# A change to a kernel

A Trainium2 kernel in raw Bass. Each change is traced through the code before it is run; then its result is given, and at the end why.

## The inputs

From the reference program:

~~~python
D_MODEL = 1024
BATCH = 1
SEQ = 512
DEPTH = 1
RET_HEADS = 4
RET_DK = 64
RET_DV = 128
RET_CHUNK = 128
DSA_HEADS = 8
DSA_KV_HEADS = 2
DSA_HD = 64
IDX_HEADS = 8
IDX_HD = 64
TOPK_MAX = 256
Q_BLOCK = 128
N_EXPERTS = 32
TOP_K = 4
D_EXPERT = D_MODEL
SWIGLU_LIMIT = 7.0
SWIGLU_ALPHA = 1.702
MOE_BLOCK = 128
EPS = 1e-6
RET_W = RET_HEADS * RET_DV
DSA_W = DSA_HEADS * DSA_HD
MIX_W = RET_W + DSA_W
IN_SPLITS = (RET_HEADS * RET_DK,
             RET_HEADS * RET_DK,
             RET_W,
             RET_W,
             DSA_HEADS * DSA_HD,
             DSA_KV_HEADS * DSA_HD,
             DSA_KV_HEADS * DSA_HD,
             IDX_HEADS * IDX_HD,
             IDX_HD,
             IDX_HEADS)
IN_COLS = sum(IN_SPLITS)
kernel_name = 'hybrid_retention_dsa_moe_layer'
_drawn_inputs = setup_inputs
def setup_inputs(seed: int = 0) -> dict:
    key = jax.random.key(seed)
    ks = jax.random.split(key, 16)
    f32 = jnp.float32
    def nrm(k, shape, scale):
        return jax.random.normal(k, shape, f32) * scale
    return {
        'x': nrm(ks[0], (BATCH, SEQ, D_MODEL), 1.0),
        'c': nrm(ks[1], (BATCH, D_MODEL), 1.0),
        'ada_w': nrm(ks[2], (DEPTH, D_MODEL, 6 * D_MODEL), 0.5 * D_MODEL ** -0.5),
        'ada_b': nrm(ks[3], (DEPTH, 6 * D_MODEL), 0.02),
        'norm1_g': 1.0 + nrm(ks[4], (DEPTH, D_MODEL), 0.02),
        'w_in': nrm(ks[5], (DEPTH, D_MODEL, IN_COLS), D_MODEL ** -0.5),
        'mix_scale': 1.0 + nrm(ks[6], (DEPTH, MIX_W), 0.02),
        'w_o': nrm(ks[7], (DEPTH, MIX_W, D_MODEL), MIX_W ** -0.5),
        'norm2_g': 1.0 + nrm(ks[8], (DEPTH, D_MODEL), 0.02),
        'router_w': nrm(ks[9], (DEPTH, D_MODEL, N_EXPERTS), D_MODEL ** -0.5),
        'router_b': nrm(ks[10], (DEPTH, N_EXPERTS), 0.01),
        'w_gu': nrm(ks[11], (DEPTH, N_EXPERTS, D_MODEL, 2 * D_EXPERT), D_MODEL ** -0.5),
        'b_gu': nrm(ks[12], (DEPTH, N_EXPERTS, 2 * D_EXPERT), 0.01),
        'w_down': nrm(ks[13], (DEPTH, N_EXPERTS, D_EXPERT, D_MODEL), D_EXPERT ** -0.5),
        'b_down': nrm(ks[14], (DEPTH, N_EXPERTS, D_MODEL), 0.01),
        'final_g': 1.0 + nrm(ks[15], (D_MODEL,), 0.02),
    }
def setup_inputs(seed=0):
    import zlib
    import numpy as np
    out = dict(_drawn_inputs(seed))
    spreads = {}
    factors = {'norm1_g': 3.105,
     'mix_scale': 6.937,
     'norm2_g': 11.527,
     'router_b': 21.462,
     'b_gu': 43.538,
     'b_down': 180.167,
     'final_g': 22.802}
    for name, (base, spread) in spreads.items():
        noise = np.random.default_rng([zlib.crc32(name.encode()), seed]).standard_normal(out[name].shape)
        drawn = base * np.exp(spread * noise) if base else spread * noise
        out[name] = __import__('jax').numpy.asarray(drawn.astype(out[name].dtype))
    for name, factor in factors.items():
        out[name] = (out[name] * factor).astype(out[name].dtype)
    return out
~~~

## The kernel

This version passes the check below. Parts that the changes do not touch are left out, as marked.

~~~python
import math
from contextlib import ExitStack
import numpy as np
import concourse.bass as bass
from concourse import mybir
ALU = mybir.AluOpType
ACT = mybir.ActivationFunctionType
AX = mybir.AxisListType
F32 = mybir.dt.float32
F32R = mybir.dt.float32r
BF16 = mybir.dt.bfloat16
I32 = mybir.dt.int32
U32 = mybir.dt.uint32
P = 128
D = 1024
S = 512
T = S // P
# ... lines 18 to 23 left out
E = 32
K = 4
# ... lines 26 to 37 left out
SLOT = 2048
SLOTS = 6
RING = 12
# ... lines 41 to 43 left out
GU, DN = 8, 4
CHUNKS = GU + DN
PARTS = 4
HALF = SLOT // 2
AHEAD = 4
# ... lines 49 to 51 left out
A_IQ = A_IK + 1
# ... lines 53 to 67 left out
AFTER_MIX = ["o00", "o01", "o10", "o11", "o20", "l0", "o21", "l1", "c0", "o30", "l2", "c1", "o31", "c2", "l3", "c3"]
SMALL = [name for name in AFTER_MIX if name[0] != "o"]
D_ = {name: D_WO + n for n, name in enumerate(AFTER_MIX)}
W_HALVES = 24
KEY_COLS = HD + IH
def parts_through(h):
    return max(h, 1)
PAIRS = [(q, 4 + (q ^ 1)) for q in range(4)]
STEPS = 4 * T
SUM_BANKS = [2, 4, 6, 0]
TURN_LAG, VALUE_LAG = 2, 3
OUT_UNITS = [(t, n, two) for t in range(T) for n in range(4) for two in range(2)]
# ... lines 80 to 86 stand in the diff
LOAD_RANK = [ORDER[:p].count("H") if m == "H" else N_WIDE + ORDER[:p].count("L") for p, m in enumerate(ORDER)]
def wide(i):
    return i >= E or ORDER[i] == "H"
def chunk_wide(n):
    i, c = divmod(n + DN, CHUNKS)
    if n < GU:
# ... lines 93 to 107 left out
def build(nc, x, c, ada_w, ada_b, norm1_g, w_in, mix_scale, w_o, norm2_g, router_w, router_b,
# ... lines 109 to 112 left out
    w_gu, b_gu, w_down, b_down = w_gu[0], b_gu[0], w_down[0], b_down[0]
# ... lines 114 to 117 left out
    b_rows_dram = nc.dram_tensor("b_rows_parts", (4, E, 256), F32, kind="Internal").ap()
    gate_dram = nc.dram_tensor("gate_rows", (S * K, 1), F32, kind="Internal").ap()
    ctx = ExitStack()
    with ctx:
        def sb(name, shape, dt=F32):
            return ctx.enter_context(nc.sbuf_tensor(name, shape, dt))
        def sem(name):
            return ctx.enter_context(nc.semaphore(name))
        banks = ctx.enter_context(nc.psum_tensor("bank", [P, 4096], F32))
        bank = [banks[:, 512 * i:512 * i + 512] for i in range(8)]
        ring = sb("ring", [P, SLOTS * SLOT])
        xs = sb("xs", [P, T, D])
# ... lines 130 to 132 left out
        def view(at, *dims):
            n = int(np.prod(dims))
            assert at + n <= AREA, (at, dims)
            v = area[:, at:at + n]
            if len(dims) == 2:
                v = v.rearrange("p (a b) -> p a b", a=dims[0])
            if len(dims) == 3:
                v = v.rearrange("p (a b c) -> p a b c", a=dims[0], b=dims[1])
            return v
# ... lines 142 to 180 left out
        uc = view(11264, D)
        ys = view(12288, D)
        upper = view(15360, 512)
        last_upper = view(13824, 512)
# ... lines 185 to 187 left out
        beyond = view(15888, NARROW)
        sg = view(13312, D)
        act = view(17408, D)
        g2_row = view(9216, D)
# ... lines 192 to 198 stand in the diff
        dist = sb("dist", [P, S])
        future = sb("future", [P, S])
        iota_p = dist[:, 0:P]
        after = dist[:, P:2 * P]
# ... lines 203 to 253 left out
        with ExitStack() as first:
            h_lo = first.enter_context(nc.sbuf_tensor("h_lo", [P, KD, S], F32R))
            h_hi = first.enter_context(nc.sbuf_tensor("h_hi", [P, KD, S], F32R))
            beyond_h = -(-nc.sbuf_base // 32) * 32
        ring_more = sb("ring_more", [P, 2 * SLOT])
        b_raw = bias_parts[:, 0:512]
        b_part = bias_parts[:, 768:768 + 3 * 256].bitcast(BF16).rearrange("p (j n) -> p j n", j=3)
        with ExitStack() as second:
# ... lines 262 to 275 stand in the diff
        gate_rows = routes[:, 640:768]
        hotC = routes[:, 512:640].rearrange("p (n e) -> p n e", e=E)
        hot32 = routes[:, 1024:1152].rearrange("p (t e) -> p t e", e=E)
        gate, gate_last = future[:, 65:66], future[:, 67:68]
# ... lines 280 to 287 left out
        landed = [sem(f"landed{i}") for i in range(SLOTS)]
        raw_in = [sem(f"raw_in{i}") for i in range(RING)]
        hi_ready, lo_ready, chunk_used = sem("hi_ready"), sem("lo_ready"), sem("chunk_used")
        bias_used, upper_moved, order_consts = sem("bias_used"), sem("upper_moved"), sem("order_consts")
# ... lines 292 to 333 left out
        b_rows_stored, b_rows_in = sem("b_rows_stored"), sem("b_rows_in")
        one_hot_cleared = sem("one_hot_cleared")
        b_down_in, b_down_ready, gate_of_ready = sem("b_down_in"), sem("b_down_ready"), sem("gate_of_ready")
        rows_left, gate_t_full, gate_t_ready = sem("rows_left"), sem("gate_t_full"), sem("gate_t_ready")
        sum_full, rows_added = sem("sum_full"), sem("rows_added")
        xt_full, xt_taken, at_full = sem("xt_full"), sem("xt_taken"), sem("at_full")
        ahi_ready, alo_ready = sem("ahi_ready"), sem("alo_ready")
        up_ready, glu_ready, act_ready, y_ready = sem("up_ready"), sem("glu_ready"), sem("act_ready"), sem("y_ready")
# ... lines 342 to 361 left out
        def raw(s):
            return chunk_raw[s][:]
# ... lines 364 to 383 left out
        class Opening:
            def __init__(self, i):
                self.i, self.n0 = i, CHUNKS * i
            def at(self, c):
                return self.n0 + c
            def raw_slot(self, c):
                return c
            def landed(self, c):
                return raw_in[c], self.i * 16 + 16
        class Later:
            def __init__(self, i):
                self.i = i
            def at(self, c):
                return self.i * CHUNKS + (c - DN)
            def raw_slot(self, c):
                return (c - DN) % RING
            def landed(self, c):
                return raw_in[self.raw_slot(c)], self.i * 16 + (16 if c >= DN else 0)
        def rows_of(t):
            rows = ring[:, t * K * D:(t + 1) * K * D] if t < T - 1 else ring_more[:]
# ... lines 404 to 414 left out
        def _(sp):
# ... lines 416 to 420 left out
            for t in range(T):
                sp.dma_start(xs[:, t, :], x[t * P:(t + 1) * P, :]).then_inc(x_in[t], 16)
            def load(n, dst, src):
                sp.dma_start(dst, src).then_inc(landed[n % SLOTS], 16)
# ... lines 425 to 436 left out
            def w_in_load(i, n):
                if i == 0:
                    load(n, wcols(n, KEY_COLS), win[:, :, 2816:2888])
                elif i in (4, 5):
                    d = wcols(n)
                    for a in range(2):
                        for b in range(2):
# ... lines 444 to 446 left out
                            if (a, b) == (1, 1):
                                q.then_inc(landed[n % SLOTS], 16)
# ... lines 449 to 467 left out
            def gu_chunk(period, c, e):
                s = period.raw_slot(c)
                sp.dma_start(raw(s), w_gu[e, c * P:(c + 1) * P, :]).then_inc(raw_in[s], 16)
            def down_chunk(period, c, q, e):
                s = period.raw_slot(c)
                src = w_down[e, 2 * q * P:(2 * q + 2) * P, :].rearrange("(p k) n -> p k n", k=2)
                sp.dma_start(raw(s).rearrange("p (k n) -> p k n", k=2), src).then_inc(raw_in[s], 16)
            def raw_free(period, c):
                sp.wait_ge(chunk_used, period.at(c) - (RING - 1))
            def up_bias(i, e):
                if not isinstance(i, int) or i >= E:
                    sp.wait_ge(bias_used, i)
                elif i > 1:
                    sp.wait_ge(bias_used, i - 1)
                bias_g = bias_of(i)
                for g in range(4):
                    sp.dma_start(bias_g[32 * g:32 * g + 3, :],
                                 bias_g_dram[g, e, :, :]).then_inc(bias_landed(i)[0], 16)
# ... lines 486 to 518 left out
            def down_chunks(i, e_before):
                period = Later(i)
                for q in range(DN):
                    raw_free(period, GU + q)
                    down_chunk(period, GU + q, q, e_before)
            def closing(i, e_before):
                period = Later(i)
# ... lines 526 to 550 stand in the diff
                opening(E, e_first)
                with sp.Fori(E + 1, ITEMS) as i:
                    e = sp.value_load(over_i[0:1, bass.ds(i - E, 1)], min_val=0, max_val=E - 1)
                    e_before = sp.value_load(over_i[0:1, bass.ds(i - (E + 1), 1)], min_val=0, max_val=E - 1)
                    gate_up_chunks(i, e)
                    down_chunks(i, e_before)
# ... lines 557 to 566 stand in the diff
                sp.dma_start(xs[:, t, :], sum_dram[t * P:(t + 1) * P, :]).then_inc(y_in[t], 16)
            for n in range(2 * T):
                t, cols = n // 2, half_cols(n)
                sp.wait_ge(out_ready, n + 1)
                sp.dma_start(out[t * P:(t + 1) * P, cols], xs[:, t, cols]).then_inc(out_done, 16)
            sp.wait_ge(out_done, 16 * 2 * T)
        @block.gpsimd
        def _(pool):
# ... lines 575 to 654 left out
            for t in range(T):
# ... lines 656 to 658 left out
                pool.dma_start(sum_dram[t * P:(t + 1) * P, :],
                               xs[:, t, :]).then_inc(first_half_stored if t < 2 else sum_stored, 16)
# ... lines 661 to 670 left out
            for g in range(4):
                rows = slice(32 * g, 32 * g + 32)
# ... lines 673 to 675 left out
            pool.dma_start(b_rows_dram.rearrange("g e n -> (g e) n"), b_down_cols).then_inc(b_rows_stored, 16)
# ... lines 677 to 694 left out
            def add_rows(i, before, rows, early=False):
                if not early:
                    pool.wait_ge(y_ready, i + 1)
# ... lines 698 to 700 left out
                if early:
                    pool.wait_ge(y_ready, i + 1)
                pool.wait_ge(aidx_ready, 1)
                pool.indirect_dma_start(out=sum_dram,
                                        out_offset=bass.IndirectOffsetOnAxis(ap=aidx[:, 0:1], axis=0),
                                        in_=rows, in_offset=None, bounds_check=last_token, oob_is_err=False,
                                        compute_op=ALU.add).then_inc(scattered, 16)
# ... lines 708 to 723 left out
            def closing(i):
                store(i, slice(i - 1, i))
                pool.wait_ge(scattered, i * 16)
# ... lines 727 to 751 left out
        def _(a):
# ... lines 753 to 757 left out
            def copy(dst, src, scale=1.0):
                return nc.scalar.activation(dst, src, ACT.Copy, scale=scale)
# ... lines 760 to 803 left out
            copy(ikT[0:HD, :], abank(A_IK)[0:HD, :]).then_inc(key_copied, 1)
            copy(iwT, abank(A_IK)[HD:KEY_COLS, :]).then_inc(act_taken, 1)
# ... lines 806 to 834 left out
            def rows_out_of_bank(half):
                a.wait_ge(rest_used, KD * (half + 1))
                copy(mrow[:, half, :], bank[7][:]).then_inc(mrow_ready, 1)
# ... lines 838 to 861 left out
            for h in range(RH):
# ... lines 863 to 867 left out
                copy(ro[:, :, h, :], b[:].rearrange("p (t e) -> p t e", t=T)).then_inc(ro_taken, 1)
# ... lines 869 to 887 left out
            def normal(t):
# ... lines 889 to 893 left out
                copy(xn2[:, t, :], xs[:, t, :], ri[:, t:t + 1]).then_inc(xn2_ready, 1)
# ... lines 895 to 910 left out
            def hi(period, c):
                n = period.at(c)
                a.wait_ge(*period.landed(c))
                if not isinstance(n, int) or n >= MAIN_CHUNKS:
                    a.wait_ge(chunk_used, n - (PARTS - 1))
                elif splits_before(n) >= PARTS:
                    a.wait_ge(chunk_used, SPLIT_CHUNKS[splits_before(n) - PARTS] + 1)
                copy(e_hi[:, c % PARTS, :], raw(period.raw_slot(c))).then_inc(hi_ready, 1)
# ... lines 919 to 928 left out
            def x_parts(i):
                for half in range(2):
                    a.wait_ge(xt_full, i * 2 + (half + 1))
                    for q in range(4):
                        k = 4 * half + q
                        last = affine(xgT[:, k, :], bank[6 + half][:, q * P:(q + 1) * P], a2[:, k:k + 1],
                                      modB[:, k:k + 1])
                    last.then_inc(xt_taken, 1)
                    if isinstance(i, int) and not wide(i):
                        continue
                    a.wait_ge(xt_taken, i * 2 + (half + 1))
                    copy(x_hi[:, 4 * half:4 * half + 4, :], xgT[:, 4 * half:4 * half + 4, :]).then_inc(xhi_ready, 1)
            def act_parts(i):
                for half in range(2):
                    a.wait_ge(at_full, i * 2 + (half - 1))
                    if isinstance(i, int) and not wide(i - 1):
                        copy(actT[:, 2 * half:2 * half + 2, :],
                             bank[6 + half][:, 0:256].rearrange("p (k n) -> p k n", k=2)).then_inc(ahi_ready, 1)
                        continue
                    copy(act_hi[:, 4 * half:4 * half + 4, :],
                         bank[6 + half].rearrange("p (k n) -> p k n", k=4)).then_inc(ahi_ready, 1)
            def glu(i, full):
                a.wait_ge(chunk_used, full)
                w = 512 if isinstance(i, int) and not wide(i) else 1024
                nc.scalar.activation(sg[:, 0:w], banks[:, 0:w], ACT.Gelu_apprx_sigmoid).then_inc(glu_ready, 1)
            def upper_rows(i):
                if not wide(i - 1):
                    a.wait_ge(chunk_used, Later(i).at(CHUNKS))
                    copy(upper[0:NARROW, :], bank[4][NARROW:P, :]).then_inc(upper_moved, 1)
            def first_opening():
# ... lines 959 to 971 left out
                a.wait_ge(chunk_used, period.at(GU))
                copy(x_hi[:, 0:4, :], xgT[:, 0:4, :]).then_inc(xhi_ready, 1)
                glu(0, period.at(GU))
                copy(x_hi[:, 4:8, :], xgT[:, 4:8, :]).then_inc(xhi_ready, 1)
# ... lines 976 to 985 left out
            def steady(i):
                period, after = Later(i), Later(i + 1)
                act_parts(i)
                for c in range(PARTS, CHUNKS):
                    hi(period, c)
                glu(i, period.at(GU))
# ... lines 992 to 997 stand in the diff
                if wide(i):
                    for c in range(PARTS, GU):
                        hi(period, c)
                early = GU if not wide(i - 1) else CHUNKS if wide(i) else GU + 2
# ... lines 1002 to 1020 stand in the diff
            hi(Opening(0), 2)
            a.wait_ge(bias_stored, 16)
            hi(Opening(0), 3)
            x_parts(0)
            a.wait_ge(gate_diff, 1)
            nc.scalar.activation(gates[:], dgate[:], ACT.Exp).then_inc(gate_exp, 1)
# ... lines 1027 to 1037 stand in the diff
                x_parts(E)
                for c in range(PARTS):
                    hi(Opening(E), c)
                opening(E)
                with a.Fori(E + 1, ITEMS) as i:
                    steady(i)
                closing(ITEMS)
            nc.scalar.activation(nmax[:, 0, 0:1], epsc[:], ACT.Sqrt)
            for t in range(T):
                a.wait_ge(rows_added, t + 1)
# ... lines 1048 to 1051 left out
        def _(pe):
# ... lines 1053 to 1062 left out
            def have(n):
                pe.wait_ge(landed[n % SLOTS], 16 * (n // SLOTS + 1))
            pe.wait_ge(consts_ready, 1)
            pe.wait_ge(small_in, 16 * 5)
            pe.transpose(abank(A_VEC)[:, 0:72], vec_in, ident[0:72, 0:72]).then_inc(act_full, 1)
# ... lines 1068 to 1114 left out
            def by_feature(j, h, width=P, steps=range(KD)):
# ... lines 1116 to 1125 left out
                rows = slice(P if A_IQ <= j < A_IQ + 4 else 0, S)
# ... lines 1127 to 1171 left out
            def by_token(o, h, t):
                pair, rows = slice(h % AHEAD, h % AHEAD + 2), slice(t * P, (t + 1) * P)
# ... lines 1174 to 1391 left out
            def table_turned():
                pe.wait_ge(table_in, 1)
                pe.transpose(bank[5][:, 0:P], tabT, ident[:]).then_inc(table_full, 1)
# ... lines 1395 to 1417 left out
            def x_turn(i, half):
                for q in range(4):
# ... lines 1420 to 1429 stand in the diff
                if isinstance(i, int) and not wide(i - 1):
                    turn_narrow(half)
                    return
                pairs = act.rearrange("p (q f k) -> p q k f", q=DN, k=2)
                for q in range(4):
                    mm = pe.transpose(bank[6 + half][:, q * P:(q + 1) * P], pairs[:, 2 * half + q // 2, q % 2, :],
                                      ident[:])
                mm.then_inc(at_full, 1)
            def gate_up(period):
# ... lines 1439 to 1448 left out
                for b in range(4):
                    rows = slice(32 * b, 32 * b + 3)
                    mm = pe.matmul(bank[b][:], ones_b[rows, :], bias_g[rows, :], start=True, stop=False)
                mm.then_inc(bias_used, 1)
                for c in range(GU):
# ... lines 1454 to 1464 left out
                    for b in range(4):
                        lo = chunk_lo[period.raw_slot(c)][:, b * 512:b * 512 + 512]
                        mm = pe.matmul(bank[b][:], x_hi[:, c, :], lo, start=False, stop=(c == GU - 1))
                    mm.then_inc(chunk_used, 1)
                    if i is 0:
                        beside_first(c)
                    if i is 1 and c == 0:
# ... lines 1472 to 1478 stand in the diff
                pe.wait_ge(up_ready, i)
                pe.wait_ge(glu_ready, i)
                bias_g = bias_of(i)
                for g in range(4):
                    rows, half = slice(32 * g, 32 * g + 3), slice(NARROW * (g % 2), NARROW * (g % 2) + NARROW)
                    mm = pe.matmul(bank[g // 2][half, :], ones_b[rows, 0:NARROW], bias_g[rows, :], start=True,
# ... lines 1485 to 1492 stand in the diff
                                       start=False, stop=(c == GU - 1))
                    mm.then_inc(chunk_used, 1)
            def down_narrow(period, c0, out, turned, between=None):
                i = period.i
                pe.wait_ge(y_ready, i)
                pe.wait_ge(ahi_ready, i * 2)
                for n in range(DN):
                    pe.wait_ge(*period.landed(c0 + n))
                    w = raw(period.raw_slot(c0 + n))
                    for k in range(2):
                        left = turned[:, 2 * (n % 2) + k, NARROW * (n // 2):NARROW * (n // 2) + NARROW]
                        for q in range(2):
                            mm = pe.matmul(out[NARROW * q:NARROW * q + NARROW, :], left,
                                           w[:, k * D + q * 512:k * D + q * 512 + 512],
                                           start=(n == 0 and k == 0), stop=(n == DN - 1 and k == 1))
                    mm.then_inc(chunk_used, 1)
                    if between is not None and n == 2:
                        between()
            def down(period, c0, between=None):
                i = period.i
                if isinstance(i, int) and not wide(i - 1):
                    down_narrow(period, c0, bank[4], actT, between)
                    return
                pe.wait_ge(y_ready, i)
                pe.wait_ge(alo_ready, wides_before(i) * 2)
                for n in range(DN):
                    c = c0 + n
                    pe.wait_ge(hi_ready, splits_before(period.at(c)) + 1)
                    for k in range(2):
                        kk = 2 * n + k
                        for q in range(2):
                            cols = slice(k * D + q * 512, k * D + q * 512 + 512)
                            hi = e_hi[:, c % PARTS, cols]
                            pe.matmul(bank[4 + q][:], act_hi[:, kk, :], hi, start=(kk == 0), stop=False)
                            pe.matmul(bank[4 + q][:], act_lo[:, kk, :], hi, start=False, stop=False)
                    pe.wait_ge(lo_ready, splits_before(period.at(c)) + 1)
                    for k in range(2):
                        kk = 2 * n + k
                        for q in range(2):
                            cols = slice(k * D + q * 512, k * D + q * 512 + 512)
                            lo = chunk_lo[period.raw_slot(c)][:, cols]
                            mm = pe.matmul(bank[4 + q][:], act_hi[:, kk, :], lo, start=False, stop=(kk == KD - 1))
                    mm.then_inc(chunk_used, 1)
                    if between is not None and n == 2:
# ... lines 1537 to 1543 stand in the diff
                    for _ in range(8):
                        pe.matmul(bank[5][:], zeros[:, 0:P], zeros[:], start=True, stop=True)
                    return
# ... lines 1547 to 1550 left out
            def turned_taken(i, half):
                if isinstance(i, int) and not wide(i - 1):
                    pe.wait_ge(ahi_ready, i * 2 + (half - 1))
                else:
                    pe.wait_ge(alo_ready, wides_before(i - 1) * 2 + (half + 1))
            def steady(i):
                period = Later(i)
                if i is not 1:
                    pe.wait_ge(act_ready, i)
                    act_turn(i, 0)
                    act_turn(i, 1)
                if isinstance(i, int) and not wide(i):
                    gate_up_narrow(period)
                else:
                    gate_up(period)
                pe.wait_ge(gathered, i * 16 + 16)
                for half in range(2):
# ... lines 1568 to 1585 stand in the diff
                act_turn(i, 1)
                down(Later(i), 0)
            for _ in range(14):
                pe.matmul(bank[0][:], zeros[:, 0:P], zeros[:], start=True, stop=True)
            opening(0)
            pe.wait_ge(tables_ready, 1)
            steady(1)
            for i in range(2, E - 1):
# ... lines 1594 to 1603 stand in the diff
                pe.wait_ge(y_ready, E + 1)
                opening(E)
                with pe.Fori(E + 1, ITEMS) as i:
# ... lines 1607 to 1622 stand in the diff
                    mm = pe.matmul(bank[SUM_BANKS[t] + half][:], one_hot[:, t, :],
                                   ys_last[:, half * 512:half * 512 + 512], start=False, stop=True)
                mm.then_inc(sum_full, 1)
# ... lines 1626 to 1632 stand in the diff
            steps = [0]
            def done(ins):
                steps[0] += 1
                ins.then_inc(dve_step, 1)
                v.wait_ge(dve_step, steps[0])
            tt, ts, stt = nc.vector.tensor_tensor, nc.vector.tensor_scalar, nc.vector.scalar_tensor_tensor
            v.wait_ge(csig_ready, 1)
            tt(sc_c[:], cs[:], csig[:], ALU.mult).then_inc(silu_ready, 1)
# ... lines 1641 to 1657 left out
            for k in range(KD):
                if k == 2:
                    w_lo_part(2)
                if k < H_DVE:
                    v.wait_ge(act_taken, A_HT + k + 1)
                    ts(h_whole[k], hbank(k)[:], a1[:, k:k + 1], modA[:, k:k + 1], ALU.mult,
                       ALU.add).then_inc(h_copied, 1)
# ... lines 1665 to 1667 left out
                tt(h_lo[:, k, :], h_whole[k], h_hi[:, k, :].bitcast(F32), ALU.subtract).then_inc(h_lo_ready, 1)
            for h in range(3, 10):
                w_lo_part(h)
            for n in range(3 * IH):
# ... lines 1672 to 1675 left out
                stt(out=o, in0=rel[:, n % 3, 0:w], scalar=iw[:, t, h:h + 1],
                    in1=future[:, S - w:S] if h == 0 else o, op0=ALU.mult, op1=ALU.add).then_inc(rel_added, 1)
# ... lines 1678 to 1682 left out
            def x_rest_half(i, half):
                v.wait_ge(xhi_ready, wides_before(i) * 2 + (half + 1))
                at = slice(4 * half, 4 * half + 4)
                tt(x_lo[:, at, :], xgT[:, at, :], x_hi[:, at, :].bitcast(F32), ALU.subtract).then_inc(xlo_ready, 1)
# ... lines 1687 to 1689 left out
            def act_rest(i):
                for half in range(2):
                    v.wait_ge(ahi_ready, i * 2 + (half - 1))
# ... lines 1693 to 1713 left out
            for t in range(T):
                v.wait_ge(rgsig_ready, t + 1)
                tt(rgs[:, t, :], dbank(D_RG + t)[:], rsig[:, t, :], ALU.mult).then_inc(dve_taken, 1)
            def gate_rows():
                v.wait_ge(g_bias_in, 64)
                v.wait_ge(mrow_ready, 3)
                for half in range(2):
                    at = slice(64 * half, 64 * half + 64)
                    tt(g_vals[at, :], mrow[at, half, :], g_vals[at, :], ALU.add).then_inc(g_ready, 1)
# ... lines 1723 to 1755 left out
            def residual(t, q):
# ... lines 1757 to 1759 left out
                tt(tmp, dbank(j)[:], g_row[:, q * 512:(q + 1) * 512], ALU.mult).then_inc(dve_taken, 1)
                v.wait_ge(dve_taken, j + 1)
                tt(o, o, tmp, ALU.add).then_inc(x2_ready, 1)
# ... lines 1763 to 1774 left out
            def mix_columns(t, first, b, taken):
                tt(hT[:, first:first + 4, t * P:(t + 1) * P], b.rearrange("p (k n) -> p k n", n=P),
                   vecT[:, 64 + first:68 + first].unsqueeze(2).broadcast_to((P, 4, P)), ALU.mult).then_inc(taken, 1)
# ... lines 1778 to 1816 left out
            def choose(t):
                j = D_[f"l{t}"]
                v.wait_ge(dve_full, j + 1)
                tt(lgt[:, t, :], dbank(j)[:, 0:E], rb[:], ALU.add).then_inc(dve_taken, 1)
# ... lines 1821 to 1827 left out
                nc.vector.tensor_reduce(hot32[:, t, :], o.rearrange("p k e -> p e k"), AX.X,
                                        ALU.add).then_inc(hot_ready, 1)
# ... lines 1830 to 1865 left out
            v.wait_ge(dve_full, D_["c0"] + 1)
# ... lines 1867 to 1883 left out
            tt(dgate[:], top8[:, :, 0:K], top8[:, :, 0:1].broadcast_to((P, T, K)), ALU.subtract).then_inc(gate_diff, 1)
# ... lines 1885 to 1928 left out
            tt(gates[:], gates[:], ri[:, 0:T].unsqueeze(2).broadcast_to((P, T, K)), ALU.mult).then_inc(gates_ready, 1)
# ... lines 1930 to 1938 left out
            def clip(i, full):
                v.wait_ge(chunk_used, full)
                w = 512 if isinstance(i, int) and not wide(i) else 1024
                ts(uc[:, 0:w], banks[:, w:2 * w], LIMIT + 1.0, 1.0 - LIMIT, ALU.min, ALU.max).then_inc(up_ready, 1)
            def swiglu(i):
                v.wait_ge(up_ready, i + 1)
                v.wait_ge(glu_ready, i + 1)
                w = 512 if isinstance(i, int) and not wide(i) else 1024
                stt(out=act[:, 0:w], in0=sg[:, 0:w], scalar=GLU_TOP, in1=uc[:, 0:w], op0=ALU.min,
                    op1=ALU.mult).then_inc(act_ready, 1)
            def narrow_rows(rows, sums, moved, scale, count):
                n = slice(0, NARROW)
                stt(out=rows[n, 0:512], in0=sums[n, :], scalar=scale[n, :], in1=g2_row[n, 0:512], op0=ALU.mult,
                    op1=ALU.mult)
                v.wait_ge(upper_moved, count)
                stt(out=rows[n, 512:1024], in0=moved[n, :], scalar=scale[n, :], in1=g2_row[n, 512:1024], op0=ALU.mult,
                    op1=ALU.mult).then_inc(y_ready, 1)
            def last_rows_out():
                v.wait_ge(chunk_used, E * CHUNKS)
                v.wait_ge(gate_in, E * 16)
                narrow_rows(ys_last, bank[0], last_upper, gate_last, N_NARROW)
                v.wait_ge(y_ready, E + 1)
            def rows_out(i, full):
                v.wait_ge(chunk_used, full)
                v.wait_ge(gate_in, i * 16)
                if i is not 1:
                    v.wait_ge(scattered, (i - 1) * 16)
                if isinstance(i, int) and not wide(i - 1):
                    narrow_rows(ys, bank[4], upper, gate, narrows_before(i))
                    return
                stt(out=ys, in0=banks[:, 2048:3072], scalar=gate, in1=g2_row, op0=ALU.mult,
                    op1=ALU.mult).then_inc(y_ready, 1)
# ... lines 1971 to 2001 left out
            def mixed(i):
# ... lines 2003 to 2013 left out
                clip(i, period.at(GU))
                if wide(i):
                    for c in held:
                        lo(period, c)
                swiglu(i)
# ... lines 2019 to 2025 stand in the diff
                rows_out(i, period.at(CHUNKS))
            def gate_sums():
                v.wait_ge(gates_ready, 1)
                done(tt(hot, hot, gates.rearrange("p t k -> p (t k)").unsqueeze(2).broadcast_to((P, T * K, E)),
# ... lines 2030 to 2034 left out
            def last_one_hot():
                done(nc.vector.tensor_copy(last_token_of[:, 4:5], tok_i[:, E - 1:E]))
                for t in range(T):
                    done(ts(last_token_of[:, t:t + 1], last_token_of[:, 4:5], -float(P * t), None, ALU.add))
                for t in range(T):
                    ts(one_hot[:, t, :], iota_p, last_token_of[:, t:t + 1], None, ALU.is_equal)
            def closing(i):
                act_rest(i)
# ... lines 2043 to 2053 stand in the diff
                x_rest(E)
                for c in range(PARTS):
# ... lines 2056 to 2060 left out
                nc.vector.memset(one_hot, 0.0).then_inc(one_hot_cleared, 1)
                v.wait_ge(one_hot_cleared, 1)
            def final(t):
                v.wait_ge(last_root, t + 1)
                done(nc.vector.reciprocal(ri[:, t:t + 1], rt[:, t:t + 1]))
                for n in (2 * t, 2 * t + 1):
                    o = xs[:, t, half_cols(n)]
                    stt(out=o, in0=o, scalar=ri[:, t:t + 1], in1=fg_row[:, half_cols(n)], op0=ALU.mult,
                        op1=ALU.mult).then_inc(out_ready, 1)
            def add_rows_of(t):
                v.wait_ge(y_in[t], 16)
                v.wait_ge(sum_full, t + 1)
                at = 512 * SUM_BANKS[t]
                tt(xs[:, t, :], xs[:, t, :], banks[:, at:at + 1024], ALU.add).then_inc(rows_added, 1)
            nc.vector.memset(flag[:], 0.0).then_inc(rows_left, 1)
            add_rows_of(0)
            for t in range(T):
                if t + 1 < T:
                    add_rows_of(t + 1)
                v.wait_ge(rows_added, t + 1)
# ... lines 2081 to 2099 left out
~~~

## The check

Each version is built for the chip and then run in the instruction-level simulator with its race detector on. The run must end, and the outputs must be finite and agree with the reference within bounds. A version can fail by a data race, a semaphore race, a deadlock, NaN or inf, wrong values, a read of memory that it has not written, or a refusal by the build. The simulator fills memory that was never written with NaN and refuses most reads of bytes that still belong to an earlier tile.

## Change 1, to the kernel above

~~~diff
--- before.py
+++ after.py
@@ -80,7 +80,7 @@
 BESIDE = [1 if 4 <= i < STEPS else 2 if i >= STEPS else 0 for i in range(STEPS + VALUE_LAG)]
 ORDER = "HH" + "LHLHLHHLHLHLHHLHLHLHHLHLHHLHLL"
 NARROW = 64
-assert len(ORDER) == E and ORDER[:2] == "HH" and ORDER[-1] == "L"
+assert len(ORDER) == E and ORDER[:2] == "HH" and ORDER[-2:] == "LL"
 N_WIDE = ORDER.count("H")
 N_NARROW = E - N_WIDE
 assert (N_WIDE - 1) * (CAP + 1) > S * K
@@ -192,7 +192,7 @@
         fg_row = view(10240, D)
         bias_pair = [view(at, 256).bitcast(BF16) for at in (14336, 15952)]
         b_down_cols = view(14592, 256)
-        one_hot, ys_last = view(17408, T, P), uc
+        ys_last = uc
         ones_b = view(15104, P // 2).bitcast(BF16)
         ident = sb("ident", [P, P])
         ones = sb("ones", [P, P])
@@ -262,14 +262,15 @@
             hT = second.enter_context(nc.sbuf_tensor("hT", [P, KD, S], F32))
             ro = hT[:, 0:4, :].rearrange("p t (h e) -> p t h e", h=RH)
         last_actT = nc.alloc_sbuf_tensor_at("last_actT", [P, 4, P], F32, offset=-(-nc.sbuf_base // 32) * 32)
+        one_hot = nc.alloc_sbuf_tensor_at("one_hot", [P, T, P], F32, offset=-(-nc.sbuf_base // 32) * 32 + 2048)[:]
         x_hi = sb("x_hi", [P, KD, P], F32R)
+        b_rows = nc.alloc_sbuf_tensor_at("b_rows", [P, D], F32, offset=-(-nc.sbuf_base // 32) * 32)[:]
         x_lo = sb("x_lo", [P, KD, P], F32R)
         routes = sb("routes", [P, 1736])
         expert_at = sb("expert_at", [1, E], I32)
         tie, load_rank, keep_rows = [nc.alloc_sbuf_tensor_at(name, [P, E], F32, offset=beyond_h + 4 * E * n)[:]
                                      for n, name in enumerate(("tie", "load_rank", "keep_rows"))]
         gate_t = routes[:, 0:128]
-        b_rows = ring[:, 4 * SLOT:4 * SLOT + D]
         last_token_of = routes[:, 768:773]
         hot = routes[:, 0:512].rearrange("p (n e) -> p n e", e=E)
         gate_of = routes[:, 640:768].rearrange("p (t e) -> p t e", e=E)
@@ -526,25 +527,40 @@
                 for q in range(DN):
                     raw_free(period, q)
                     down_chunk(period, q, q, e_before)
+            def down_bias():
+                for t in range(T):
+                    sp.dma_start(b_rows[32 * t:32 * t + 32, :].rearrange("e (g n) -> e g n", g=4),
+                                 b_rows_dram.rearrange("g e n -> e g n")).then_inc(b_rows_in, 16)
+            def last_chunks(i, e, e_before):
+                period = Later(i)
+                for q in range(DN):
+                    raw_free(period, q)
+                    if q == 0:
+                        sp.wait_ge(b_rows_stored, 16)
+                        down_bias()
+                    down_chunk(period, q, q, e_before)
+                for c in range(GU):
+                    raw_free(period, DN + c)
+                    s = period.raw_slot(DN + c)
+                    sp.dma_start(raw(s), w_gu[e, c * P:(c + 1) * P, :]).then_inc(raw_in[s], 16)
             sp.wait_ge(act_taken, A_RV + 2 * T)
             for g in range(4):
                 rows = slice(32 * g, 32 * g + 32)
                 sp.dma_start(b_raw[rows, 0:512], b_gu[:, 512 * g:512 * g + 512]).then_inc(bias_in, 16)
             opening(0, 0)
             e_before, e = 0, 1
-            for i in range(1, E):
+            for i in range(1, E - 1):
                 gate_up_chunks(i, e)
                 if i == 1:
                     down_chunks(i, e_before)
                     sp.wait_ge(tables_ready, 1)
-                if i + 1 < E:
-                    e_next = sp.value_load(expert_at[0:1, i + 1:i + 2], min_val=0, max_val=E - 1)
-                    up_bias(i + 1, e_next)
+                e_next = sp.value_load(expert_at[0:1, i + 1:i + 2], min_val=0, max_val=E - 1)
+                up_bias(i + 1, e_next)
                 if i > 1:
                     down_chunks(i, e_before)
                 e_before, e = e, e_next
-            closing(E, e_before)
-            sp.wait_ge(b_rows_stored, 16)
+            last_chunks(E - 1, e, e_before)
+            closing(E, e)
             n_over = sp.value_load(over_i[0:1, 16:17], min_val=0, max_val=OVER)
             with sp.If(n_over > 0):
                 e_first = sp.value_load(over_i[0:1, 0:1], min_val=0, max_val=E - 1)
@@ -557,10 +573,7 @@
                 e_last = sp.value_load(over_i[0:1, OVER - 1:OVER], min_val=0, max_val=E - 1)
                 closing(ITEMS, e_last)
                 sp.wait_ge(chunk_used, CHUNKS * ITEMS)
-            sp.wait_ge(chunk_used, CHUNKS * (E - 1) + 1)
-            for t in range(T):
-                sp.dma_start(b_rows[32 * t:32 * t + 32, :].rearrange("e (g n) -> e g n", g=4),
-                             b_rows_dram.rearrange("g e n -> e g n")).then_inc(b_rows_in, 16)
+                down_bias()
             sp.wait_ge(all_scattered, 1)
             sp.wait_ge(chunk_used, MAIN_CHUNKS - 2)
             for t in range(T):
@@ -992,6 +1005,16 @@
                 x_parts(i + 1)
                 for c in range(PARTS):
                     hi(after, c)
+            def last_mixed():
+                period = Later(E - 1)
+                act_parts(E - 1)
+                a.wait_ge(chunk_used, period.at(DN))
+                copy(upper[0:NARROW, :], bank[4][NARROW:P, :]).then_inc(upper_moved, 1)
+                a.wait_ge(gate_t_full, 1)
+                copy(gate_t, bank[5][:, 0:P]).then_inc(gate_t_ready, 1)
+                glu(E - 1, period.at(CHUNKS))
+                a.wait_ge(at_full, 2 * E)
+                copy(last_actT[:], bank[6].rearrange("p (k n) -> p k n", k=4)).then_inc(ahi_ready, 2)
             def mixed(i):
                 period, after = Later(i), Later(i + 1)
                 act_parts(i)
@@ -1002,19 +1025,13 @@
                 for c in range(GU, early):
                     hi(period, c)
                 glu(i, period.at(GU))
-                if i + 1 < E:
-                    x_parts(i + 1)
+                x_parts(i + 1)
                 if wide(i - 1):
                     for c in range(early, CHUNKS):
                         hi(period, c)
-                if i + 1 < E and wide(i + 1):
+                if wide(i + 1):
                     for c in range(PARTS):
                         hi(after, c)
-                if i + 1 == E:
-                    for half in range(2):
-                        a.wait_ge(at_full, 2 * E + (half - 1))
-                        copy(last_actT[:, 2 * half:2 * half + 2, :],
-                             bank[6 + half][:, 0:256].rearrange("p (k n) -> p k n", k=2)).then_inc(ahi_ready, 1)
                 upper_rows(i)
             def closing(i):
                 act_parts(i)
@@ -1027,11 +1044,10 @@
             nc.scalar.activation(nmax[:, 0, 0:1], epsc[:], ACT.Gelu_apprx_sigmoid)
             first_opening()
             a.wait_ge(tables_ready, 1)
-            for i in range(1, E):
+            for i in range(1, E - 1):
                 mixed(i)
             n_over = a.value_load(over_i[0:1, 16:17], min_val=0, max_val=OVER)
-            a.wait_ge(gate_t_full, 1)
-            copy(gate_t, bank[6][:, 0:P]).then_inc(gate_t_ready, 1)
+            last_mixed()
             a.wait_ge(chunk_used, MAIN_CHUNKS)
             copy(last_upper[0:NARROW, :], bank[0][NARROW:P, :]).then_inc(upper_moved, 1)
             with a.If(n_over > 0):
@@ -1420,10 +1436,11 @@
                     k = 4 * half + q
                     mm = pe.transpose(bank[6 + half][:, q * P:(q + 1) * P], xg[:, k * P:(k + 1) * P], ident[:])
                 mm.then_inc(xt_full, 1)
-            def turn_narrow(half):
+            def turn_narrow(half, out=None):
                 pairs = act[:, 0:512].rearrange("p (q f k) -> p q k f", q=2, k=2)
                 for k in range(2):
-                    mm = pe.transpose(bank[6 + half][:, k * P:(k + 1) * P], pairs[:, half, k, :], ident[:])
+                    o = bank[6 + half] if out is None else out[:, 256 * half:256 * half + 256]
+                    mm = pe.transpose(o[:, k * P:(k + 1) * P], pairs[:, half, k, :], ident[:])
                 mm.then_inc(at_full, 1)
             def act_turn(i, half):
                 pe.wait_ge(xt_taken, i * 2 + (half + 1))
@@ -1472,7 +1489,7 @@
                         pe.wait_ge(act_ready, 1)
                         act_turn(1, 0)
                         act_turn(1, 1)
-            def gate_up_narrow(period):
+            def gate_up_narrow(period, c0=0):
                 i = period.i
                 pe.wait_ge(*bias_landed(i))
                 pe.wait_ge(xt_taken, i * 2 + 2)
@@ -1485,8 +1502,8 @@
                                    stop=False)
                 mm.then_inc(bias_used, 1)
                 for c in range(GU):
-                    pe.wait_ge(*period.landed(c))
-                    w = raw(period.raw_slot(c))
+                    pe.wait_ge(*period.landed(c0 + c))
+                    w = raw(period.raw_slot(c0 + c))
                     for g in range(4):
                         half = slice(NARROW * (g % 2), NARROW * (g % 2) + NARROW)
                         mm = pe.matmul(bank[g // 2][half, :], xgT[:, c, 0:NARROW], w[:, 512 * g:512 * g + 512],
@@ -1537,7 +1554,7 @@
                         between()
             def gate_turn():
                 pe.wait_ge(gate_of_ready, 1)
-                pe.transpose(bank[6][:, 0:P], gate_rows, ident[:]).then_inc(gate_t_full, 1)
+                pe.transpose(bank[5][:, 0:P], gate_rows, ident[:]).then_inc(gate_t_full, 1)
             def opening(i):
                 gate_up(Opening(i))
                 if i == 0:
@@ -1568,18 +1585,33 @@
                     turned_taken(i, half)
                     x_turn(i + 1, half)
                 down(period, GU)
-            def last_act_turn():
-                pe.wait_ge(act_ready, E)
+            def bias_sum(t, half, first=True):
+                rows = slice(32 * t, 32 * t + 32)
+                return pe.matmul(bank[SUM_BANKS[t] + half][:], gate_t[rows, :],
+                                 b_rows[rows, half * 512:half * 512 + 512], start=first, stop=not first)
+            def first_bias_sums(loads):
+                pe.wait_ge(gate_t_ready, 1)
+                pe.wait_ge(y_ready, E)
+                pe.wait_ge(b_rows_in, 64 * loads)
                 for half in range(2):
-                    turned_taken(E - 1, half)
-                    turn_narrow(half)
+                    bias_sum(0, half)
+                    bias_sum(1, half)
+            def end_first_bias_sums():
+                for half in range(2):
+                    bias_sum(0, half, False)
+                    bias_sum(1, half, False)
             def last_steady():
                 period = Later(E - 1)
                 pe.wait_ge(act_ready, E - 1)
                 act_turn(E - 1, 0)
                 act_turn(E - 1, 1)
-                gate_up_narrow(period)
-                down(period, GU, last_act_turn)
+                down(period, 0, gate_turn)
+                gate_up_narrow(period, DN)
+                first_bias_sums(1)
+                pe.wait_ge(act_ready, E)
+                for half in range(2):
+                    turned_taken(E - 1, half)
+                    turn_narrow(half, bank[6])
             def closing(i):
                 pe.wait_ge(act_ready, i)
                 act_turn(i, 0)
@@ -1594,10 +1626,10 @@
                 steady(i)
             n_over = pe.value_load(over_i[0:1, 16:17], min_val=0, max_val=OVER)
             last_steady()
-            down_narrow(Later(E), 0, bank[0], last_actT, gate_turn)
+            down_narrow(Later(E), 0, bank[0], last_actT)
             with pe.If(n_over > 0):
+                end_first_bias_sums()
                 pe.wait_ge(gathered, E * 16)
-                pe.wait_ge(gate_t_ready, 1)
                 for half in range(2):
                     pe.wait_ge(ahi_ready, 2 * E)
                     x_turn(E, half)
@@ -1607,16 +1639,10 @@
                     steady(i)
                 closing(ITEMS)
                 pe.wait_ge(y_ready, ITEMS + 1)
-            pe.wait_ge(gate_t_ready, 1)
-            pe.wait_ge(b_rows_in, 64)
-            pe.wait_ge(y_ready, E)
-            def bias_sum(t, half):
-                rows = slice(32 * t, 32 * t + 32)
-                return pe.matmul(bank[SUM_BANKS[t] + half][:], gate_t[rows, :],
-                                 b_rows[rows, half * 512:half * 512 + 512], start=True, stop=False)
-            for half in range(2):
-                for t in range(T - 1):
-                    bias_sum(t, half)
+                first_bias_sums(2)
+            bias_sum(2, 0)
+            bias_sum(3, 1)
+            bias_sum(2, 1)
             pe.wait_ge(rows_left, 1)
             def last_rows(t):
                 for half in range(2):
@@ -1626,7 +1652,6 @@
             for t in range(T - 1):
                 last_rows(t)
             bias_sum(T - 1, 0)
-            bias_sum(T - 1, 1)
             last_rows(T - 1)
         @block.vector
         def _(v):
@@ -2019,7 +2044,7 @@
                 if not wide(i):
                     for c in held:
                         lo(period, c)
-                if i + 1 < E and wide(i + 1):
+                if wide(i + 1):
                     x_rest(i + 1)
                     for c in range(PARTS):
                         lo(after, c)
@@ -2043,11 +2068,14 @@
                 rows_out(i, i * CHUNKS)
                 v.wait_ge(y_ready, i + 1)
             first_opening()
-            for i in range(1, E):
+            for i in range(1, E - 1):
                 mixed(i)
             n_over = v.value_load(over_i[0:1, 16:17], min_val=0, max_val=OVER)
             gate_sums()
             last_one_hot()
+            rows_out(E - 1, Later(E - 1).at(DN))
+            clip(E - 1, Later(E - 1).at(CHUNKS))
+            swiglu(E - 1)
             last_rows_out()
             with v.If(n_over > 0):
                 v.wait_ge(scattered, E * 16)
~~~

### Trace

1. The diff, hunk by hunk.
- The assert now wants `ORDER[-2:] == "LL"`.
- `one_hot` leaves `view(17408…)` (the bytes of `act`) for offset base+2048, beside `last_actT` and under `x_hi`. `b_rows` leaves the ring for the bytes of `x_lo`.
- SP: `down_bias`, `last_chunks`; the loop ends at i=30; `down_bias` repeats inside the If.
- ACT: `last_mixed`; `gate_t` comes from bank 5; `ahi_ready` is raised by 2.
- PE: `turn_narrow` gets `out`, `gate_up_narrow` gets `c0`, `gate_turn` goes to bank 5, and the bias sums are split.
- PE, last period: down(30) comes before gate_up(31).
- DVE: `gate_sums` and `last_one_hot` come before `rows_out(31)`, `clip(31)`, `swiglu(31)`.

2. Assert and helpers. ORDER ends "LHLL", so expert 29 is wide and 30 and 31 are narrow. `mixed(30)` now calls `x_parts(31)` unconditionally, which is wanted, and `wide(31)` is false.

3. Raw ring counts. `Later(31).at(c)` = 368+c. SP loads c=0..3 (down of expert 30) into slots 8..11, then `w_gu` into `raw_slot(4+c)` = 0..7. Slot 8 has its 31st load, 496 = `i*16+0`. Slot 0 has its 32nd load, 512 = `i*16+16`. PE waits for exactly those through `down(period, 0…)` and `landed(c0 + c)` with c0=4. `raw_free` asks 357..368, and PE reaches 368 at the end of steady(30), so nothing circles. `closing(E, e)` loads 380..383 into slots 8..11 and needs at most 372. After the loop `e_before` is expert 30 and `e` is expert 31, so each load takes the right weights.

4. Does `b_rows` destroy live `x_lo`? Both hold 4096 bytes per partition. The last main-path reader of `x_lo` is gate_up(29), ending at chunk_used = 29*12+4 = 352. `down_bias` follows `raw_free(period, 0)`, chunk_used>=357. Closed. The DRAM source is covered by `sp.wait_ge(b_rows_stored, 16)`; the pool store is issued ahead of the `add_rows` code in program text. The wait is for all 64 increments of four DMAs, a full total as the Trainium skill's DMA page demands.

5. `last_actT` takes 0..2047 and `one_hot` 2048..4095 of the `x_hi` bytes; the rounded `b_rows` offset starts at 4096. DVE writes `one_hot` after `mixed(30)`, which waits for chunk_used 368, later than gate_up(29). ACT writes `last_actT` later still. `iota_p` and `last_token_of` keep their names and places. The `done` waits order the token scalars before the `is_equal` operations. Closed.

6. Last period on PE. `act_ready` 31 comes from swiglu(30); at_full becomes 61 and 62. `act_parts(31)` waits for those and raises ahi_ready to 62. Down waits for y_ready 31, meaning rows_out(30), and ahi_ready 62. Wide down(29) used banks 4 and 5, both read by then. After n=2, `gate_turn` writes bank 5 while the open group is in bank 4. It needs `gate_of_ready`, which DVE can reach after 368. The inside of `gate_sums` is left out, but its printed input wait is `gates_ready`.

7. Bank 4 at 372: ACT reads partitions 64..127 while DVE reads 0..63. The Trainium skill's PSUM page keeps different quadrants free of collision. `upper_moved` counts narrow experts below 31, equal to `narrows_before(31)`. Old contents of `upper` were consumed before y_ready 31, which PE awaited before reaching 372. Closed.

8. gate_up(31) writes banks 0 and 1 after up_ready and glu_ready 31, ending at 372+8 = 380. `clip` and `glu` wait for `period.at(CHUNKS)` = 380. `glu` overwrites `sg`, whose old reader swiglu(30) is behind act_ready 31.

9. `first_bias_sums(1)` writes banks 2, 3, 4, 5. Banks 2 and 3 were last read by clip(29). Bank 4 is released by `pe.wait_ge(y_ready, E)`: rows_out(31) gives 32, after upper_moved. Bank 5 is released by `gate_t_ready`. Could ACT be stuck? It copies `upper` first, then `gate_t`, then waits for 380, all produced by PE before these waits. The first two row tiles address different banks, so no row-tile collision arises.

10. Final turning. Both halves go to bank 6, at columns 0..255 and 256..511. The only outstanding reader was `act_parts(31)` half 0, released by ahi_ready 61. ACT waits for at_full 64, copies four blocks, index 2*half+k as before, and adds 2 to ahi_ready: 62+2 = 64, the value `down_narrow(Later(E)…)` awaits. Is an increment of 2 legal? The Trainium skill's overview says compute semaphores step by 1. Every printed wait wants 64 or a value at most 62, so nothing needs 63; whether the builder objects is not shown. This stays a small risk.

11. Down of 31 goes to bank 0 after act_ready 32, hence after glu's read. chunk_used ends at 384; ACT and DVE then read different halves. DVE writes `ys_last` over `uc` only after 384, which implies swiglu(31) completed.

12. Remaining sums: bank 6 was copied (ahi_ready 64), bank 1 was clipped (act_ready 32), and bank 7 was read by `act_parts(31)`. Bank 0 is written after `rows_left`. All eight targets get one start, and no other start touches banks 2..5 between a bias sum and `last_rows` on the main path, so has_written bits survive. t=0..3 × two halves are each summed once.

13. Overflow path. `end_first_bias_sums` closes the groups in banks 2..5; the openings overwrite banks 2 and 3, and `down` in `steady` and `closing` overwrites banks 4 and 5. `x_parts(E)` and `x_rest(E)` destroy `one_hot` and `b_rows` only after PE's `xt_full`, which follows its first reads of `b_rows`. SP reloads `b_rows` after `chunk_used, CHUNKS * ITEMS`, and PE waits for 128 in `first_bias_sums(2)`. `one_hot` is zeroed by the printed memset. Banks 0 and 1 are reused after `y_ready, E + 1`. Closed.

14. Removed waits. The wait for 373 protected only the old ring place of `b_rows`. The removed `gate_t_ready`, `b_rows_in` and `y_ready` waits on PE all occur in `first_bias_sums`, before every later bias sum. Pool code sees the same y_ready values in the same sequence.

15. Weighing: no race, cycle or value fault was found. The riskiest new access is `b_rows` over `x_lo`, closed by `raw_free` at 357 against 352, with `b_rows_in` before the read. What remains is the increment by 2 and the left-out lines. A pass is forecast.

Verdict before the run: it passes the check (chance of passing: 84 in 100).

### Result

The version passed the check. It also gave the right result on a Trainium2 chip.

## Why change 1 passed

A near version failed with a data race:

~~~text
PsumBankConflict: PSUM bank conflict (core 0): Activation READ(bank) and the earlier PE WRITE(bank) both use PSUM bank 6, partitions 0-31, and nothing orders them: the earlier instruction is PE instruction #5255 and engine Activation is only synchronized with PE instructions through #5253.
Prior Instruction I-12675 :  PE Matmult out=[dt.float32@bank_set+3456:[[4096, 128], [1, 128]]] in=[dt.float32@ident_set:[[128, 128], [1, 128]], dt.float32@area_set+17665:[[18432, 128], [2, 128]]] start_tensor_calc=True stop_tensor_calc=True is_transpose=True tile_size=(128, 128) tile_position=(0, 0)  update:S[at_full]++1
[cut]
~~~

From that version to this one (the hunks that bear on the fault; 8 others are left out):

~~~diff
--- before.py
+++ after.py
@@ -1014,9 +1014,6 @@
                 copy(gate_t, bank[5][:, 0:P]).then_inc(gate_t_ready, 1)
                 glu(E - 1, period.at(CHUNKS))
-                for half in range(2):
-                    a.wait_ge(at_full, 2 * E + (half - 1))
-                    copy(last_actT[:, 2 * half:2 * half + 2, :],
-                         bank[6][:, 256 * half:256 * half + 256].rearrange("p (k n) -> p k n",
-                                                                           k=2)).then_inc(ahi_ready, 1)
+                a.wait_ge(at_full, 2 * E)
+                copy(last_actT[:], bank[6].rearrange("p (k n) -> p k n", k=4)).then_inc(ahi_ready, 2)
             def mixed(i):
                 period, after = Later(i), Later(i + 1)
~~~

The easiest place to break is the last turn, which now puts both halves of expert 31's activations into bank 6. `a.wait_ge(at_full, 2 * E)` waits for 64, so all four transposes have finished before ACT reads the bank in one copy.

The near version's ACT waited for 63 before reading the first half, while PE could already be writing the second. The message's output offset 3456 is 6*512 + 384, and its input offset 17665 is 17408 + 257. That is the `half` 1, `k` 1 transpose, the one that raises `at_full` to 64. ACT was ordered only through #5253, likely the last transpose of `half` 0. The read and write used disjoint columns, yet the conflict is per bank and partition quadrant. That rule comes from the message, and the Trainium skill's PSUM page states it too.

In the kernel before the change the same two-step waits were safe, because `bank[6 + half]` gave each half its own bank. The single copy also explains the increment of 2: `down_narrow` still waits for `ahi_ready` 64, from 62. In the other direction, `turned_taken(E - 1, half)` waits for 61 and 62, so the previous turn has been copied out.

The trace in hindsight. The forecast was right. Step 10 decided it: both halves in bank 6, and a copy only after 64. It did not say that a wait for 63 would collide.

Step 10 is false in "Every printed wait wants 64 or a value at most 62". `act_rest(i)` waits for `i * 2 + (half - 1)`, which is 65 and 66 at i = 33 on the overflow path. No wait wants 63, so its conclusion stands.

Its doubt over the increment of 2 is settled: this build accepted it, and the chip run was right, although the skill's overview says compute semaphores step by 1.

Step 6 rested on left-out lines inside `gate_sums`. Step 13 concerns the overflow path, which the result does not show to have run.

To carry over. When a change packs two outputs that had a PSUM bank each into one bank, check that the reader of the first waits for the last write to that bank in the same partitions, or that the later write waits for that read, even where the columns are disjoint.
